# A change to a kernel

A Trainium2 kernel in raw Bass. Each change is traced through the code before it is run; then its result is given, and at the end why.

## The inputs

From the reference program:

~~~python
D_MODEL = 1024
BATCH = 1
SEQ = 256
DEPTH = 1
NSA_HEADS = 8
NSA_KV_HEADS = 2
NSA_HEAD_DIM = 64
CMP_BLOCK = 32
CMP_STRIDE = 16
CMP_HIDDEN = 256
SEL_BLOCK = 64
SEL_TOPK = 8
WINDOW = 512
Q_BLOCK = 64
FORCE_BONUS = 1e4
GLA_HEADS = 4
GLA_KEY_DIM = 64
GLA_VAL_DIM = 128
GLA_CHUNK = 64
GLA_GATE_RANK = 16
GLA_TAU = 16.0
ROPE_THETA = 500000.0
ROPE_DIM = NSA_HEAD_DIM // 4
N_EXPERTS = 32
TOP_K = 4
D_FF = 1024
SWIGLU_LIMIT = 7.0
SWIGLU_ALPHA = 1.702
EXPERT_BLOCK = 256
EPS = 1e-6
NEG_INF = -1e30
NSA_WIDTH = NSA_HEADS * NSA_HEAD_DIM
NSA_KV_WIDTH = NSA_KV_HEADS * NSA_HEAD_DIM
GLA_KEY_WIDTH = GLA_HEADS * GLA_KEY_DIM
GLA_WIDTH = GLA_HEADS * GLA_VAL_DIM
IN_SIZES = (NSA_WIDTH, NSA_KV_WIDTH, NSA_KV_WIDTH, NSA_KV_WIDTH, NSA_KV_WIDTH, NSA_KV_WIDTH, NSA_KV_WIDTH,
            NSA_HEADS * 3, GLA_KEY_WIDTH, GLA_KEY_WIDTH, GLA_WIDTH, GLA_GATE_RANK, GLA_WIDTH)
IN_WIDTH = sum(IN_SIZES)
kernel_name = 'hybrid_nsa_gla_moe_block'
~~~

The reference program's inputs, by name, type and shape:

~~~text
x: float32 [1, 256, 1024]
positions: int32 [1, 256]
norm1_g: float32 [1, 1024]
w_in: float32 [1, 1024, 2856]
nsa_q_norm_g: float32 [1, 64]
nsa_k_norm_g: float32 [1, 3, 64]
cmp_pos_k: float32 [1, 32, 64]
cmp_w1_k: float32 [1, 2048, 256]
cmp_w2_k: float32 [1, 256, 64]
cmp_pos_v: float32 [1, 32, 64]
cmp_w1_v: float32 [1, 2048, 256]
cmp_w2_v: float32 [1, 256, 64]
gla_w_gate: float32 [1, 16, 256]
gla_b_gate: float32 [1, 256]
gla_norm_g: float32 [1, 128]
w_out: float32 [1, 1024, 1024]
norm2_g: float32 [1, 1024]
w_router: float32 [1, 1024, 32]
b_router: float32 [1, 32]
w_gate_up: float32 [1, 32, 1024, 2048]
b_gate_up: float32 [1, 32, 2048]
w_down: float32 [1, 32, 1024, 1024]
b_down: float32 [1, 32, 1024]
~~~

## The kernel

This version passes the check below. Parts that the changes do not touch are left out, as marked.

~~~python
import math
import numpy as np
import concourse.bass as bass
from concourse import mybir
from contextlib import ExitStack
F32 = mybir.dt.float32
F32R = mybir.dt.float32r
I32 = mybir.dt.int32
ALU = mybir.AluOpType
ACT = mybir.ActivationFunctionType
AX = mybir.AxisListType
P = 128
S, D = 256, 1024
NT = S // P
DK = D // P
DH = 64
HKV, G = 2, 4
HQ = HKV * G
# ... lines 19 to 24 left out
E, TOPK, FF = 32, 4, 1024
CAP = 64
# ... lines 27 to 32 left out
IN_PIECES = [(0, 512), (512, 1024), (1024, 1304), (1304, 1816), (1816, 2328), (2328, 2856)]
NF = len(IN_PIECES) + 4
NSLOT = 6
SLOTW = [max([512] + [b - a for a, b in IN_PIECES[i::NSLOT]]) * DK for i in range(NSLOT)]
PIECES = 6
UP_COLS = [0, FF, 512, FF + 512]
UNITS = [(0, 1), (2, 3), (4, 5), (6,)]
NU = len(UNITS)
NV = NU - 1
SPLIT = sum(len(u) for u in UNITS)
RING = 2
PROJ = [("q", 0, 512), ("kv", 512, 512), ("w", 1024, 280), ("gqk", 1304, 512), ("gv", 1816, 512),
        ("glr", 2328, 16), ("gr", 2344, 512)]
# ... lines 46 to 52 stand in the diff
FILLER = -3e38
MAGIC = 12582912.0
TWO_PI = (6.28125, 0.0019340515136718750, 2 * math.pi - 6.28125 - 0.0019340515136718750)
PI32 = 3.1415925
def decoder_layer(nc, x, positions, norm1_g, w_in, nsa_q_norm_g, nsa_k_norm_g, cmp_pos_k, cmp_w1_k, cmp_w2_k,
                  cmp_pos_v, cmp_w1_v, cmp_w2_v, gla_w_gate, gla_b_gate, gla_norm_g, w_out, norm2_g,
                  w_router, b_router, w_gate_up, b_gate_up, w_down, b_down, out):
    ctx = ExitStack()
    with ctx:
        place = [(nc.sbuf_base + 31) // 32 * 32]
        def at(name, shape, dt, offset):
            return nc.alloc_sbuf_tensor_at(name, shape, dt, offset=offset)
# ... lines 65 to 70 left out
        ident = sb("ident", [P, P])
        ones = sb("ones", [P, P])
# ... lines 73 to 77 left out
        bias_t = sb("bias_t", [P, 2 * FF // P, E])
        rounds_f = sb("rounds_f", [P, 4])
        rounds_i = sb("rounds_i", [P, 1], I32)
        token = sb("token", [P, 4])
# ... lines 82 to 85 left out
        gu = sb("gu", [P, 2, 512])
# ... lines 87 to 89 left out
        a_hl = sb("a_hl", [P, DK, 2 * CAP], F32R)
        onehot = sb("onehot", [P, NT, CAP], F32R)
        pgr = sb("pgr", [P, NT, 2, CAP])
        pgw = sb("pgw", [P, NT, 2, CAP])
        pgt = sb("pgt", [P, S], F32R)
        gslot = sb("gslot", [P, 1])
        yh = sb("yh", [P, D], F32R)
        yl = sb("yl", [P, D], F32R)
        loop_end = place[0]
        place[0] = shared
        xr = sb("xr", [P, NT, D])
        xn_at = place[0]
        xn = sb("xn", [P, NT, D])
        xt_at = place[0]
# ... lines 104 to 117 left out
        kst_at = place[0]
# ... lines 119 to 122 left out
        pt_at = place[0]
        pt = sb("pt", [P, 2, 2 * G * P])
# ... lines 125 to 129 left out
        wrt = sb("wrt", [P, DK, E])
        brt = sb("brt", [P, E])
# ... lines 132 to 136 left out
        stri = sb("stri", [P, P])
# ... lines 138 to 157 left out
        st = sb("st", [P, 800])
        assert place[0] <= nc.sbuf_usable_end, (place[0], nc.sbuf_usable_end)
        assert loop_end <= loga_at
        g1b = at("g1b", [P, D], F32, sq_at)
        junk = at("junk", [P, D], F32, qt_at)
# ... lines 163 to 169 stand in the diff
        sgr = at("sgr", [P, NT, 512], F32, en_at)
# ... lines 171 to 177 stand in the diff
        pcs = at("pcs", [P, NT, G, DH], F32, sq_at + 4096)
        rtmp = at("rtmp", [P, 4, 12, RD // 2], F32, hid_at)
        otmp = at("otmp", [P, G * DH], F32, sq_at + 3072)
        otmp2 = at("otmp2", [P, NT, G * DH], F32, en_at)
        osum = rr[:, :, 0:HQ, :]
        go = gqk
        qd, kd, kstate = gqk[:, :, 0:256], en, es
        banks = [ctx.enter_context(nc.psum_tensor(f"bank{i}", [P, 512], F32)) for i in range(8)]
        t_bank, x_bank = banks[6], banks[7]
        st_used = [0]
        def stc(*shape):
            n = int(np.prod(shape))
            v = st[:, st_used[0]:st_used[0] + n]
            st_used[0] += n
            if len(shape) == 2:
                v = v.rearrange("p (a b) -> p a b", b=shape[1])
            if len(shape) == 3:
                v = v.rearrange("p (a b c) -> p a b c", b=shape[1], c=shape[2])
            return v
        ms_x, rs_x, nw_x = stc(NT), stc(NT), stc(NT)
        ms_r, rs_r, nw_r = stc(NT, 12), stc(NT, 12), stc(NT, 12)
# ... lines 199 to 204 stand in the diff
        lg, lgm = stc(NT, E + TOPK), stc(NT, E + TOPK)
# ... lines 206 to 219 stand in the diff
        def slot(i, width):
            return stage[i % NSLOT][:, 0:DK * width].rearrange("p (k n) -> p k n", k=DK)
        def front_slot(i):
            if i < len(IN_PIECES):
                return slot(i, IN_PIECES[i][1] - IN_PIECES[i][0])
            return slot(i, 512)
        def comp_slot(i):
            return stage[i % NSLOT][:, 0:16 * HID].rearrange("p (k n) -> p k n", k=16)
        def front_arrived(eng, i):
            eng.wait_ge(s[f"stage{i % NSLOT}"], 16 * (i // NSLOT + 1))
# ... lines 230 to 241 left out
        def front_used(eng, i):
            if i < len(IN_PIECES):
                eng.wait_ge(s["proj_full"], NT * (i + 1 + (i == len(IN_PIECES) - 1)))
            elif i < len(IN_PIECES) + 2:
                eng.wait_ge(s["h_full"], i - len(IN_PIECES) + 1)
            else:
                eng.wait_ge(s["wo_full"], NT * (i - len(IN_PIECES) - 1))
        block = ctx.enter_context(nc.Block())
        @block.sync
        def _(sp):
            for ti in range(NT):
                sp.dma_start(xr[:, ti, :], x[0, ti * P:(ti + 1) * P, :]).then_inc(s["x"], 16)
            sp.dma_start(g1b[:], norm1_g[0].partition_broadcast(P)).then_inc(s["g1"], 16)
            for i in range(NF):
# ... lines 256 to 259 left out
                if i < len(IN_PIECES):
                    src, dst = split_k(w_in[0])[:, :, IN_PIECES[i][0]:IN_PIECES[i][1]], front_slot(i)
                elif i < len(IN_PIECES) + 2:
                    src = split_k((cmp_w1_k, cmp_w1_v)[i - len(IN_PIECES)][0])
                    dst = comp_slot(i)
                else:
                    m = i - len(IN_PIECES) - 2
                    src, dst = split_k(w_out[0])[:, :, 512 * m:512 * (m + 1)], front_slot(i)
                sp.dma_start(dst, src).then_inc(s[f"stage{i % NSLOT}"], 16)
# ... lines 269 to 271 left out
            sp.wait_ge(s["rounds"], 1)
# ... lines 273 to 283 left out
        def _(pool):
# ... lines 285 to 310 left out
            for dst, src in small:
                pool.dma_start(dst, src, allow_slow_non_contiguous=True).then_inc(s["small"], 16)
# ... lines 313 to 326 left out
            step(nc.gpsimd.memset(blk[0:CH, 0:CH], 1.0))
            step(nc.gpsimd.memset(blk[CH:P, CH:P], 1.0))
            step(nc.gpsimd.memset(stri[:], 1.0))
            select(stri[:], ALU.is_gt, 0.0, 0, [[1, P]], -1)
            step(nc.gpsimd.iota(iota_i[:], [[1, CAP]], base=0, channel_multiplier=0))
# ... lines 332 to 338 stand in the diff
                ks = UNITS[-1]
                pool.wait_ge(s["wh"], it * (PIECES * NU) + (j + 1) * NU)
                nc.gpsimd.tensor_tensor(wl[:, j % RING, ks[0]:ks[-1] + 1, :], slot(NF + j, 512)[:, ks[0]:ks[-1] + 1, :],
                                        wh[:, j % RING, ks[0]:ks[-1] + 1, :].bitcast(F32), ALU.subtract)\
                    .then_inc(s["wl_pool"], 1)
            pool.wait_ge(s["rounds"], 1)
            last_step = pool.value_load(rounds_i[0:1, 0:1], min_val=E - 1, max_val=ROUNDS * E - 1)
            with pool.Fori(0, last_step + 1) as it:
                for j in range(PIECES):
                    split_low(it, j)
        @block.scalar
        def _(act):
            n_act = [0]
            def rstd(what, a, r):
                act.wait_ge(s["ms_" + what], 1)
                link(nc.scalar.activation(r, a, ACT.Ln))
                nc.scalar.activation(r, r, ACT.Exp, scale=-0.5).then_inc(s["rs_" + what], 1)
            def link(ins):
                n_act[0] += 1
                ins.then_inc(s["act"], 1)
                act.wait_ge(s["act"], n_act[0])
# ... lines 360 to 390 left out
            def evac_pt(i):
# ... lines 392 to 394 left out
                last.then_inc(s["pts"], 1)
            def exps(i):
                br, ti, h = GROUPS[i]
                keys = P * (ti + 1)
                act.wait_ge(s["nmax"], i + 1)
                for g in range(G):
                    v = pb[:, i % 2, g * keys:(g + 1) * keys]
                    nc.scalar.activation(v, v, ACT.Exp, bias=smax[:, i, g:g + 1], scale=SCALE,
                                         accum_out=sden[:, i, g:g + 1]).then_inc(s["pexp"], 1)
# ... lines 404 to 409 left out
            nc.scalar.activation(rope[:, 3, :, :], rope[:, 0, :, :], ACT.Sin, scale=0.5).then_inc(s["sin"], 1)
# ... lines 411 to 419 left out
            for q in range(3):
# ... lines 421 to 424 left out
                else:
                    nc.scalar.copy(kst[:], banks[4][:].rearrange("p (b t) -> p b t", b=2)).then_inc(s["qrt"], 1)
# ... lines 427 to 441 left out
            nc.scalar.copy(post[:], banks[6][:, 0:32].rearrange("p (c k) -> p c k", c=2)).then_inc(s["post"], 1)
# ... lines 443 to 445 left out
            nc.scalar.copy(glrt[0:16, :], banks[7][0:16, 0:S]).then_inc(s["glrt"], 1)
# ... lines 447 to 451 left out
            nc.scalar.activation(en[:], en[:], ACT.Ln, bias=1.0).then_inc(s["e1"], 1)
# ... lines 453 to 459 left out
            nc.scalar.activation(en[:], b, ACT.Exp, scale=-1.0).then_inc(s["bexp"], 1)
# ... lines 461 to 464 left out
            act.wait_ge(s["dec_full"], 1)
            nc.scalar.activation(dect[:], banks[7][:, 0:8].rearrange("p (h c) -> p h c", h=2), ACT.Exp)\
                .then_inc(s["dec"], 1)
            for t, b in ((qdt, banks[5]), (kdt, banks[6])):
                act.wait_ge(s["qdt_full"], 1 if t is qdt else 2)
                nc.scalar.copy(t[:], b[:].rearrange("p (h t) -> p h t", h=2)).then_inc(s["qdt"], 1)
# ... lines 471 to 477 left out
            exps(7)
            act.wait_ge(s["kct_full"], 1)
            nc.scalar.copy(kct[0:DH, :], banks[7][0:DH, 0:NCMP])
            nc.scalar.copy(kct[DH:P, :], banks[7][0:DH, HKO:NCW]).then_inc(s["kct"], 1)
            evac_pt(7)
# ... lines 483 to 513 stand in the diff
                    act.wait_ge(s["unit_free"], it * (PIECES * NU) + j * NU + q + 1)
                    nc.scalar.copy(wh[:, j % RING, ks[0]:ks[-1] + 1, :], slot(NF + j, 512)[:, ks[0]:ks[-1] + 1, :])\
                        .then_inc(s["wh"], 1)
            def gather_evac(fill, half):
                act.wait_ge(s["xfill"], fill)
                nc.scalar.copy(xs[:, 4 * half:4 * half + 4, :], x_bank[:].rearrange("p (k n) -> p k n", k=4))\
                    .then_inc(s["x_free"], 1)
            def up_evac(it, n):
                act.wait_ge(s["block_full"], it * PIECES + n + 1)
                act.wait_ge(s["merged"], it * 4 + n + 1)
                nc.scalar.copy(gu[:, n % 2, :], banks[4 + n % 2][:]).then_inc(s["gu"], 1)
            def down_high(it, m):
                act.wait_ge(s["block_full"], it * PIECES + 5 + m)
                act.wait_ge(s["comb"], it * NT + NT)
                act.wait_ge(s["gslot"], it + 1)
                nc.scalar.activation(yh[:, 512 * m:512 * (m + 1)], banks[4 + m][:], ACT.Copy, scale=gslot[:])\
                    .then_inc(s["yh"], 1)
            def act_half(it, hf):
                act.wait_ge(s["hb"], it * 2 + hf + 1)
                nc.scalar.activation(sig[:], hb[:, 0, :, :], ACT.Sigmoid, scale=ALPHA).then_inc(s["sigm"], 1)
                act.wait_ge(s["actf"], it * 2 + hf + 1)
                nc.scalar.copy(a_hl[:, 4 * hf:4 * hf + 4, 0:CAP], actf[:]).then_inc(s["ahi"], 1)
            def body(it, last):
# ... lines 537 to 548 left out
                if not last:
                    gather_evac(it * 3 + 4, 1)
                act.wait_ge(s["xfill"], it * 3 + (3 if last else 5))
                act.wait_ge(s["yl"], it * 2 + 2)
                nc.scalar.copy(gslot[:], x_bank[:, S:S + 1]).then_inc(s["gslot"], 1)
                nc.scalar.copy(pgt[:], x_bank[:, 0:S]).then_inc(s["x_free"], 1)
                if not last:
                    split_high(it + 1, 0)
                down_high(it, 0)
# ... lines 558 to 569 stand in the diff
        @block.vector
        def _(dve):
            n_dve = [0]
            V = nc.vector
            def link(ins):
# ... lines 575 to 586 stand in the diff
                                            op0=ALU.mult, op1=ALU.add, accum_out=ms_x[:, ti:ti + 1]))
            V.tensor_scalar(ms_x, ms_x, 1.0 / D, EPS, ALU.mult, ALU.add).then_inc(s["ms_x"], 1)
            dve.wait_ge(s["ms_x"], 1)
            newton("x", ms_x, rs_x, nw_x)
            dve.wait_ge(s["g1"], 16)
            for ti in range(NT):
                V.scalar_tensor_tensor(out=xn[:, ti, :], in0=xr[:, ti, :], scalar=rs_x[:, ti:ti + 1], in1=g1b[:],
# ... lines 594 to 615 left out
            V.tensor_scalar(ms_r, ms_r, 1.0 / DH, EPS, ALU.mult, ALU.add).then_inc(s["ms_r"], 1)
# ... lines 617 to 626 left out
            for ti in range(NT):
# ... lines 628 to 636 left out
                V.tensor_tensor(lo, rtmp[:, 0], rtmp[:, 1], ALU.subtract).then_inc(s["qr_ready"], 1)
                V.tensor_tensor(hi, rtmp[:, 2], rtmp[:, 3], ALU.add).then_inc(s["qr_ready"], 1)
# ... lines 639 to 643 left out
            def soft(i):
                br, ti, h = GROUPS[i]
                keys = P * (ti + 1)
                dve.wait_ge(s["sc_full"], i + 1)
                mask = cmask[:, 2 * P - keys:2 * P] if ti == 0 else cmask[:]
                per = 512 // keys
                for b in range(G // per):
                    V.tensor_tensor(pb[:, i % 2, b * 512:b * 512 + 512].rearrange("p (g k) -> p g k", g=per),
                                    banks[b][:].rearrange("p (g k) -> p g k", g=per),
                                    mask.unsqueeze(1).to_broadcast([P, per, keys]), ALU.add).then_inc(s["soft"], 1)
# ... lines 654 to 656 left out
                V.tensor_scalar(smax[:, i, :], smax[:, i, :], -SCALE, None, ALU.mult).then_inc(s["nmax"], 1)
            def gather_out(i):
                br, ti, h = GROUPS[i]
                dve.wait_ge(s["pexp"], G * (i + 1))
# ... lines 661 to 665 left out
                if br == 0:
                    V.tensor_tensor(o, pv, bc(scoef[:, i, :], DH), ALU.mult).then_inc(s["pv_read"], 1)
                else:
                    tmp = otmp[:].rearrange("p (g d) -> p g d", g=G)
                    V.tensor_tensor(tmp, pv, bc(scoef[:, i, :], DH), ALU.mult).then_inc(s["pv_read"], 1)
                    dve.wait_ge(s["pv_read"], i + 1)
# ... lines 672 to 680 left out
            for c in range(2):
                V.memset(tb[:, c, :, NCMP:HKO], 0.0)
                for h in range(HKV):
                    steps_of = kx[:, c, h, :].rearrange("p (n k) -> p k n", k=8)
                    for half in range(2):
                        k8 = slice(8 * half, 8 * half + 8)
                        V.tensor_tensor(tb[:, c, k8, h * HKO:h * HKO + NCMP], steps_of[:, :, half:half + NCMP],
                                        bc(post[:, c, k8], NCMP), ALU.add).then_inc(s["tb"], 1)
# ... lines 689 to 713 left out
            for par in range(2):
                dve.wait_ge(s["at_full"], par + 1)
                V.tensor_tensor(ats[:, par].rearrange("p t h n -> p (t h) n"),
                                banks[5 + par][:].rearrange("p (a n) -> p a n", a=4),
                                tri[:].unsqueeze(1).to_broadcast([P, 4, P]), ALU.mult).then_inc(s["ats"], 1)
            dve.wait_ge(s["kc_full"], 1)
            link(V.tensor_copy(kcn[:], banks[7][0:NCW, 0:DH]))
            V.tensor_copy(vcs[:], banks[7][0:NCW, DH:2 * DH]).then_inc(s["kcn"], 1)
            link(V.tensor_tensor(kcq[:], kcn[:], kcn[:], ALU.mult))
            link(V.reduce_sum(ms_k[0:NCW, :], kcq[:], AX.X))
            V.tensor_scalar(ms_k[0:NCW, :], ms_k[0:NCW, :], 1.0 / DH, EPS, ALU.mult, ALU.add).then_inc(s["ms_k"], 1)
# ... lines 725 to 749 left out
            for ti in range(NT):
                for par in range(2):
                    dve.wait_ge(s["o_full"], 2 * ti + par + 1)
                    V.tensor_copy(go[:, ti, :].rearrange("p (h r d) -> p h r d", h=2, r=2)[:, :, par, :],
                                  banks[O_BANKS[ti][par]][:, 0:2 * DV].rearrange("p (h d) -> p h d", h=2))\
                        .then_inc(s["go"], 1)
            dve.wait_ge(s["go"], 2 * NT)
            link(V.tensor_tensor(gsq[:], go[:], go[:], ALU.mult))
            link(V.tensor_reduce(ms_g, gsq[:].rearrange("p t (h d) -> p t h d", h=GH), AX.X, ALU.add))
            V.tensor_scalar(ms_g, ms_g, 1.0 / DV, EPS, ALU.mult, ALU.add).then_inc(s["ms_g"], 1)
# ... lines 760 to 764 left out
            V.tensor_tensor(go[:], go[:], gr[:], ALU.mult).then_inc(s["glaout"], 1)
# ... lines 766 to 781 left out
            for h in range(HKV):
# ... lines 783 to 785 left out
                for ti in range(NT):
                    last = V.tensor_tensor(v[:, ti], v[:, ti],
                                           mc01[:, ti, :].unsqueeze(1).to_broadcast([P, G, NCMP]), ALU.mult)
                last.then_inc(s["pc"], 1)
                dve.wait_ge(s["pc"], h + 1)
                link(V.tensor_reduce(cd, v, AX.X, ALU.add))
            link(V.tensor_scalar(cden, cden, 0.5, None, ALU.max))
            link(V.reciprocal(cden, cden))
            link(V.tensor_tensor(cden, cden, gates[:, :, :, 0], ALU.mult))
            for h in range(HKV):
                dve.wait_ge(s["oc_full"], h + 1)
                if h:
# ... lines 798 to 835 stand in the diff
            V.tensor_tensor(lgr, lg[:, :, 0:E], bc(ntop, E), ALU.add).then_inc(s["ntop"], 1)
            link(V.memset(top[:, :, TOPK:8], FILLER))
            for ti in range(NT):
                link(V.match_replace(lgm[:, ti, :], top[:, ti, :], lg[:, ti, :], -FILLER))
            V.tensor_tensor(msk, lgm[:, :, 0:E], lg[:, :, 0:E], ALU.not_equal).then_inc(s["msk"], 1)
            dve.wait_ge(s["msk"], 1)
            dve.wait_ge(s["gexp"], 1)
            link(V.tensor_tensor(gate, gate, msk, ALU.mult))
            link(V.tensor_reduce(gsum, gate, AX.X, ALU.add))
            link(V.reciprocal(gsum, gsum))
            V.tensor_tensor(gate, gate, bc(gsum, E), ALU.mult).then_inc(s["gate"], 1)
            dve.wait_ge(s["gate"], 1)
# ... lines 848 to 860 stand in the diff
            V.tensor_scalar(rounds_i[:], rounds_f[:, 0:1], float(E - 1), None, ALU.add).then_inc(s["rounds"], 1)
            def split_low(it, j):
                for q, ks in enumerate(UNITS[:NV]):
                    dve.wait_ge(s["wh"], it * (PIECES * NU) + j * NU + q + 1)
                    V.tensor_tensor(wl[:, j % RING, ks[0]:ks[-1] + 1, :], slot(NF + j, 512)[:, ks[0]:ks[-1] + 1, :],
                                    wh[:, j % RING, ks[0]:ks[-1] + 1, :].bitcast(F32), ALU.subtract)\
                        .then_inc(s["wl"], 1)
            def down_low(it, m):
                dve.wait_ge(s["yh"], it * 2 + m + 1)
                V.scalar_tensor_tensor(out=yl[:, 512 * m:512 * (m + 1)], in0=banks[4 + m][:], scalar=gslot[:],
                                       in1=yh[:, 512 * m:512 * (m + 1)].bitcast(F32),
                                       op0=ALU.mult, op1=ALU.subtract).then_inc(s["yl"], 1)
# ... lines 873 to 881 left out
            def swiglu(it, hf):
                dve.wait_ge(s["merged"], it * 4 + 2 * hf + 4)
                bias = bias_t[:].rearrange("p (a b c) e -> p b a c e", a=2, b=2)[:, hf, :, :, bass.ds(it % E, 1)]
                V.tensor_tensor(hb[:], t_bank[:].rearrange("p (a c n) -> p a c n", a=2, c=4),
                                bias.to_broadcast([P, 2, 4, CAP]), ALU.add).then_inc(s["t_free"], 1)
                dve.wait_ge(s["t_free"], it * 2 + hf + 2)
                V.tensor_scalar(hb[:, 0], hb[:, 0], LIMIT, None, ALU.min).then_inc(s["hb"], 1)
                V.tensor_scalar(hb[:, 1], hb[:, 1], LIMIT, -LIMIT, ALU.min, ALU.max).then_inc(s["loopdve"], 1)
                dve.wait_ge(s["hb"], it * 2 + hf + 1)
                dve.wait_ge(s["loopdve"], it * 4 + 2 * hf + 1)
                V.scalar_tensor_tensor(out=hb[:, 1], in0=hb[:, 1], scalar=1.0, in1=hb[:, 0],
                                       op0=ALU.add, op1=ALU.mult).then_inc(s["loopdve"], 1)
                dve.wait_ge(s["loopdve"], it * 4 + 2 * hf + 2)
# ... lines 895 to 897 left out
                V.tensor_tensor(a_hl[:, 4 * hf:4 * hf + 4, CAP:], actf[:],
                                a_hl[:, 4 * hf:4 * hf + 4, 0:CAP].bitcast(F32), ALU.subtract).then_inc(s["a_hl"], 1)
            def one_hot(it):
                V.tensor_tensor(onehot[:], slots_of(1), place_of(posm, it, 1), ALU.is_equal).then_inc(s["onehot"], 1)
            def body(it, last):
# ... lines 903 to 905 left out
                V.tensor_tensor(pgr[:], slots_of(2), place_of(posm, it, 1, 1), ALU.is_equal).then_inc(s["pgr"], 1)
                dve.wait_ge(s["pgr"], it + 1)
                V.tensor_tensor(pgw[:], pgr[:], place_of(gates4, it, 1, 1), ALU.mult).then_inc(s["pgw"], 1)
                split_low(it, 2)
                split_low(it, 3)
                swiglu(it, 0)
                split_low(it, 4)
                swiglu(it, 1)
                split_low(it, 5)
                if not last:
                    split_low(it + 1, 0)
                down_low(it, 0)
# ... lines 918 to 938 stand in the diff
            for ti in range(NT):
                dve.wait_ge(s["comb"], last_step * NT + NT + ti + 1)
                for m in range(2):
                    V.tensor_copy(yout[:, ti, 512 * m:512 * (m + 1)], banks[2 * ti + m][:]).then_inc(s["yout"], 1)
        @block.tensor
        def _(pe):
            mm, tp = nc.tensor.matmul, nc.tensor.transpose
# ... lines 946 to 979 left out
            def scores(i):
                br, ti, h = GROUPS[i]
                keys = P * (ti + 1)
                if i:
                    pe.wait_ge(s["nmax"], i)
# ... lines 985 to 989 left out
                last.then_inc(s["sc_full"], 1)
            def values(i):
                br, ti, h = GROUPS[i]
                n = ti + 1
                if i:
                    pe.wait_ge(s["pts"], i)
                for g in range(G):
                    pe.wait_ge(s["pexp"], G * i + g + 1)
# ... lines 998 to 1002 left out
                if i:
                    pe.wait_ge(s["pv_read"], i)
                pe.wait_ge(s["pts"], i + 1)
# ... lines 1006 to 1079 left out
            last.then_inc(s["dec_full"], 1)
# ... lines 1081 to 1107 left out
            last.then_inc(s["kc_full"], 1)
# ... lines 1109 to 1111 left out
            tp(banks[7][0:DH, 0:NCW], kcn[:], ident[0:NCW, 0:NCW]).then_inc(s["kct_full"], 1)
# ... lines 1113 to 1125 left out
            for ti in range(NT):
                for par in range(2):
                    pe.wait_ge(s["ats"], par + 1)
                    b = banks[O_BANKS[ti][par]]
                    if ti and par:
                        pe.wait_ge(s["go"], 1)
                    for hp in range(2):
# ... lines 1133 to 1135 left out
                        for j in range(2):
                            ci = 2 * ti + j
                            if ci:
                                last = mm(b[64 * j:64 * j + 64, hp * DV:(hp + 1) * DV],
                                          qdt[par * 64:par * 64 + 64, hp, ti * P + 64 * j:ti * P + 64 * j + 64],
                                          sta[par * 64:par * 64 + 64, hp, ci - 1, :], start=False, stop=True,
                                          skip_group_check=True)
                    last.then_inc(s["o_full"], 1)
            pe.wait_ge(s["kct"], 1)
            for h in range(HKV):
                pe.wait_ge(s["go"], h + 2)
                for ti in range(NT):
                    for g in range(G):
                        last = mm(banks[6 + h][:, ti * 64 + g * NCMP:ti * 64 + (g + 1) * NCMP],
# ... lines 1150 to 1226 stand in the diff
                for c in range(4):
                    k = 4 * half + c
                    for hl in range(2):
                        for ti in range(NT):
                            last = mm(x_bank[:, c * P + hl * CAP:c * P + (hl + 1) * CAP],
                                      h2s[:, ti, hl, k * P:(k + 1) * P], onehot[:, ti, :],
                                      start=ti == 0, stop=ti == NT - 1)
                last.then_inc(s["xfill"], 1)
            def block_products(it, j, lhs, first=0, end=NU):
# ... lines 1236 to 1238 left out
                elif j < 2:
                    pe.wait_ge(s["yl"], it * 2 + j + 1)
                else:
                    pe.wait_ge(s["gu"], it * 4 + j - 1)
                pe.wait_ge(s[f"stage{expert_slot(j)}"], it * 16 + 16 * (front_loads(j) + 1))
                w = slot(NF + j, 512)
                for q, ks in list(enumerate(UNITS))[first:end]:
                    if lhs is a_hl and q in (0, 2):
                        pe.wait_ge(s["a_hl"], it * 2 + 1 + q // 2)
# ... lines 1248 to 1254 left out
                    last.then_inc(s["unit_free"], 1)
# ... lines 1256 to 1260 left out
            def merge(it, n):
                pe.wait_ge(s["gu"], it * 4 + n + 1)
                if n % 2 == 0:
                    pe.wait_ge(s["t_free"], it * 2 + n // 2 + 1)
# ... lines 1265 to 1268 left out
            def combine(it, ti):
                pe.wait_ge(s["yl"], it * 2 + 2)
# ... lines 1271 to 1275 left out
            def slots(it, fill):
                pe.wait_ge(s["x_free"], fill)
                pe.wait_ge(s["pgw"], it + 1)
# ... lines 1279 to 1284 left out
            def body(it, last):
# ... lines 1286 to 1296 left out
                merge(it, 3)
                combine(it, 1)
                block_products(it, 4, a_hl, 0, 2)
                if not last:
                    gather(it * 3 + 4, it + 2, 1)
# ... lines 1302 to 1310 stand in the diff
            pe.wait_ge(s["x_free"], last_step * 3 + 3)
            body(last_step, True)
            for ti in range(NT):
                combine(last_step + 1, ti)
def kernel(x, positions, norm1_g, w_in, nsa_q_norm_g, nsa_k_norm_g, cmp_pos_k, cmp_w1_k, cmp_w2_k,
           cmp_pos_v, cmp_w1_v, cmp_w2_v, gla_w_gate, gla_b_gate, gla_norm_g, w_out, norm2_g,
           w_router, b_router, w_gate_up, b_gate_up, w_down, b_down):
# ... lines 1318 to 1334 left out
~~~

## The check

Each version is built for the chip and then run in the instruction-level simulator with its race detector on. The run must end, and the outputs must be finite and agree with the reference within bounds. A version can fail by a data race, a semaphore race, a deadlock, NaN or inf, wrong values, a read of memory that it has not written, or a refusal by the build. The simulator fills memory that was never written with NaN and refuses most reads of bytes that still belong to an earlier tile.

## Change 1, to the kernel above

~~~diff
--- before.py
+++ after.py
@@ -46,7 +46,6 @@
 GROUPS = [(br, ti, h) for br in range(2) for ti in range(NT) for h in range(HKV)]
 PROJ_BANKS = [4, 5, 6, 7, 4, 5, 6, 7, 5, 6, 7, 5, 6, 7]
 PT_BANKS = (2, 3)
-WO_BANKS = (0, 1, 2, 3)
 O_BANKS = [(5, 6), (7, 5)]
 N_SMALL = 14
 N_CONST = 20
@@ -163,7 +162,8 @@
         kx = at("kx", [P, 2, HKV, P], F32, xt_at)
         tb = at("tb", [P, 2, 16, NCW], F32, xt_at + 2048)
         g2b = at("g2b", [P, D], F32, xt_at)
-        bdn = at("bdn", [E, D], F32, xt_at + 4096)
+        sqx = xr
+        bdn = at("bdn", [E, D], F32, kst_at)
         pb = at("pb", [P, 2, G * S], F32, xn_at)
         ot = at("ot", [P, DK, S], F32, xn_at)
         sta = at("sta", [P, 2, 3, DV], F32, sq_at)
@@ -171,7 +171,7 @@
         gsq = at("gsq", [P, NT, 512], F32, loga_at)
         brow = at("brow", [E, 2 * FF], F32, pt_at)
         h2t = at("h2t", [P, DK, S], F32, qt_at)
-        gtt = at("gtt", [E, S], F32, kst_at)
+        gtt = at("gtt", [E, S], F32, pt_at)
         h2 = at("h2", [P, NT, D], F32, gv_at)
         h2s = at("h2s", [P, NT, 2, D], F32R, loga_at)
         yout = at("yout", [P, NT, D], F32, loga_at)
@@ -199,6 +199,7 @@
         ms_k, rs_k, nw_k = stc(1), stc(1), stc(1)
         ms_g, rs_g, nw_g = stc(NT, GH), stc(NT, GH), stc(NT, GH)
         ms_y, rs_y, nw_y = stc(NT), stc(NT), stc(NT)
+        ms2 = stc(NT, 2)
         gsig = stc(NT, 24)
         cmax, cden = stc(NT, HQ), stc(NT, HQ)
         smax, sden, scoef = stc(8, G), stc(8, G), stc(8, G)
@@ -206,14 +207,14 @@
         top, msk, gate, lgr = stc(NT, 8), stc(NT, E), stc(NT, E), stc(NT, E)
         gsum, ntop, cnts = stc(NT), stc(NT), stc(E)
         s = {n: ctx.enter_context(nc.semaphore("s_" + n)) for n in (
-            "oc_read dec_full "
+            "oc_read dec_full sqy rs_fine bdn "
             "proj_full h_full wo_full x g1 rounds block_full wl wl_pool yout out const hid g2 pv_full brow small act rope "
             "sin xt_full xt proj kx_full kx post_full post qt_full qt glrt_full glrt z_full absz e1 qr_full qrt "
             "sigh b_full bexp dec esd es ht_full hidt qdt_full qdt kct_full kct u_full sgr csub cexp pct_full pct "
             "pt_full pts nmax pexp ot_full ot h2 h2hi h2t_full h2t bias_full bias ntop gexp gt_full gtt unit_free "
             "wh xfill x_free merged gu comb hb yh yl sigm actf ahi dve ms_x xn ms_r rn tb qr_ready loga qd "
             "kc_full kcn ms_k at_full ats sta o_full go ms_g glaout cs_full csc pc oc_full osum_c sc_full soft "
-            "pv_read osum x1 ms_y h2s rt_full msk gate pos_full t_free loopdve a_hl onehot pgr pgw gslot yinit rs_x rs_r "
+            "pv_read osum ms_y h2s rt_full msk gate pos_full t_free loopdve a_hl onehot pgr pgw gslot rs_x rs_r "
             "rs_k rs_g rs_y stage0 stage1 stage2 stage3 stage4 stage5 ").split()}
         def split_k(w):
             return w.rearrange("(k p) n -> p k n", p=P)
@@ -332,7 +333,9 @@
             assert c[0] == N_CONST, c[0]
             pool.wait_ge(s["hid"], 2)
             pool.dma_start(g2b[:], norm2_g[0].partition_broadcast(P)).then_inc(s["g2"], 16)
-            pool.dma_start(bdn[:], b_down[0]).then_inc(s["g2"], 16)
+            pool.wait_ge(s["sc_full"], 8)
+            pool.wait_ge(s["kc_full"], 1)
+            pool.dma_start(bdn[:], b_down[0]).then_inc(s["bdn"], 16)
             pool.wait_ge(s["oc_full"], 2)
             pool.dma_start(brow[:], b_gate_up[0]).then_inc(s["brow"], 16)
             def split_low(it, j):
@@ -483,31 +486,50 @@
             act.wait_ge(s["u_full"], 3)
             nc.scalar.activation(sgr[:], gr[:], ACT.Sigmoid).then_inc(s["sgr"], 1)
             rstd("g", ms_g, rs_g)
+            for q in range(2):
+                act.wait_ge(s["ot_full"], q + 1)
+                nc.scalar.copy(ot[:, 4 + 2 * q:6 + 2 * q, :], banks[4 + q][:].rearrange("p (k t) -> p k t", k=2))\
+                    .then_inc(s["ot"], 1)
             act.wait_ge(s["csub"], 1)
             for h in range(HKV):
                 v = pcs[:, :, :, h * HKO:h * HKO + NCMP]
                 nc.scalar.activation(v, v, ACT.Exp, scale=SCALE).then_inc(s["cexp"], 1)
             for ti in range(NT):
                 act.wait_ge(s["pct_full"], ti + 1)
-                nc.scalar.copy(pt[0:DH, 0, ti * 512:(ti + 1) * 512], banks[PT_BANKS[ti]][0:DH, :]).then_inc(s["pct"], 1)
-            for q in range(4):
-                act.wait_ge(s["ot_full"], q + 1)
-                nc.scalar.copy(ot[:, 2 * q:2 * q + 2, :], banks[4 + q][:].rearrange("p (k t) -> p k t", k=2))\
+                nc.scalar.copy(pt[0:DH, 0, ti * 512:(ti + 1) * 512], banks[6 + ti][0:DH, :]).then_inc(s["pct"], 1)
+            for q in range(2):
+                act.wait_ge(s["ot_full"], q + 3)
+                nc.scalar.copy(ot[:, 2 * q:2 * q + 2, :], banks[6 + q][:].rearrange("p (k t) -> p k t", k=2))\
                     .then_inc(s["ot"], 1)
+            def square(q):
+                m, ti = q // 2, q % 2
+                act.wait_ge(s["wo_full"], q + 1)
+                nc.scalar.activation(sqx[:, ti, 512 * m:512 * (m + 1)], banks[2 * ti + m][:], ACT.Square,
+                                     accum_out=ms2[:, ti, m:m + 1]).then_inc(s["sqy"], 1)
+            def h2t_evac(q):
+                m, ti = q // 2, q % 2
+                act.wait_ge(s["h2t_full"], q + 1)
+                nc.scalar.copy(h2t[:, 4 * m:4 * m + 4, ti * P:(ti + 1) * P],
+                               banks[4 + q][:].rearrange("p (k t) -> p k t", k=4)).then_inc(s["h2t"], 1)
+            square(0)
+            square(1)
+            h2t_evac(0)
+            square(2)
+            h2t_evac(1)
+            square(3)
+            h2t_evac(2)
             rstd("y", ms_y, rs_y)
-            for ti in range(NT):
-                act.wait_ge(s["h2"], ti + 1)
-                nc.scalar.copy(h2s[:, ti, 0, :], h2[:, ti, :]).then_inc(s["h2hi"], 1)
-            for q in range(4):
-                act.wait_ge(s["h2t_full"], q + 1)
-                nc.scalar.copy(h2t[:, 2 * q:2 * q + 2, :], banks[4 + q][:].rearrange("p (k t) -> p k t", k=2))\
-                    .then_inc(s["h2t"], 1)
-            act.wait_ge(s["bias_full"], 1)
-            nc.scalar.copy(bias_t[:], banks[0][:].rearrange("p (k e) -> p k e", e=E)).then_inc(s["bias"], 1)
+            h2t_evac(3)
+            act.wait_ge(s["rs_fine"], 1)
+            for ti in range(NT):
+                nc.scalar.activation(h2s[:, ti, 0, :], h2[:, ti, :], ACT.Copy, scale=rs_y[:, ti:ti + 1])\
+                    .then_inc(s["h2hi"], 1)
             act.wait_ge(s["ntop"], 1)
             nc.scalar.activation(gate, lgr, ACT.Exp).then_inc(s["gexp"], 1)
+            act.wait_ge(s["bias_full"], 1)
+            nc.scalar.copy(bias_t[:], banks[4][:].rearrange("p (k e) -> p k e", e=E)).then_inc(s["bias"], 1)
             act.wait_ge(s["gt_full"], 1)
-            nc.scalar.copy(gtt[:], banks[4][0:E, 0:S]).then_inc(s["gtt"], 1)
+            nc.scalar.copy(gtt[:], banks[5][0:E, 256:256 + S]).then_inc(s["gtt"], 1)
             def split_high(it, j):
                 act.wait_ge(s[f"stage{expert_slot(j)}"], it * 16 + 16 * (front_loads(j) + 1))
                 for q, ks in enumerate(UNITS):
@@ -558,12 +580,12 @@
                 if not last:
                     split_high(it + 1, 1)
                 down_high(it, 1)
+            split_high(0, 0)
+            gather_evac(1, 0)
+            gather_evac(2, 1)
+            split_high(0, 1)
             act.wait_ge(s["rounds"], 1)
             last_step = act.value_load(rounds_i[0:1, 0:1], min_val=E - 1, max_val=ROUNDS * E - 1)
-            gather_evac(1, 0)
-            gather_evac(2, 1)
-            split_high(0, 0)
-            split_high(0, 1)
             with act.Fori(0, last_step) as it:
                 body(it, False)
             body(last_step, True)
@@ -575,12 +597,16 @@
                 n_dve[0] += 1
                 ins.then_inc(s["dve"], 1)
                 dve.wait_ge(s["dve"], n_dve[0])
-            def newton(what, a, r, w):
+            def newton(what, a, r, w, done=None):
                 dve.wait_ge(s["rs_" + what], 1)
                 link(V.tensor_tensor(w, r, r, ALU.mult))
                 link(V.tensor_tensor(w, w, a, ALU.mult))
                 link(V.tensor_scalar(w, w, -0.5, 1.5, ALU.mult, ALU.add))
-                link(V.tensor_tensor(r, r, w, ALU.mult))
+                if done is None:
+                    link(V.tensor_tensor(r, r, w, ALU.mult))
+                else:
+                    V.tensor_tensor(r, r, w, ALU.mult).then_inc(done, 1)
+                    dve.wait_ge(done, 1)
             dve.wait_ge(s["x"], 16 * NT)
             for ti in range(NT):
                 link(V.tensor_tensor_reduce(out=junk[:], in0=xr[:, ti, :], in1=xr[:, ti, :], scale=1.0, scalar=0.0,
@@ -798,38 +824,32 @@
                     dve.wait_ge(s["osum_c"], NT * h)
                 for ti in range(NT):
                     V.tensor_tensor(otmp2[:, ti].rearrange("p (g d) -> p g d", g=G),
-                                    banks[h][:, ti * 256:(ti + 1) * 256].rearrange("p (g d) -> p g d", g=G),
+                                    banks[4 + h][:, ti * 256:(ti + 1) * 256].rearrange("p (g d) -> p g d", g=G),
                                     bc(cden[:, ti, h * G:(h + 1) * G], DH), ALU.mult).then_inc(s["oc_read"], 1)
                 dve.wait_ge(s["oc_read"], NT * (h + 1))
                 for ti in range(NT):
                     o = osum[:, ti, h * G:(h + 1) * G, :]
                     V.tensor_tensor(o, o, otmp2[:, ti].rearrange("p (g d) -> p g d", g=G), ALU.add)\
                         .then_inc(s["osum_c"], 1)
+            dve.wait_ge(s["g2"], 16)
             for q in range(4):
                 m, ti = q // 2, q % 2
                 dve.wait_ge(s["wo_full"], q + 1)
-                xv = xr[:, ti, 512 * m:512 * (m + 1)]
-                V.tensor_tensor(xv, xv, banks[WO_BANKS[q]][:], ALU.add).then_inc(s["x1"], 1)
-            dve.wait_ge(s["x1"], 4)
-            for ti in range(NT):
-                link(V.tensor_tensor_reduce(out=junk[:], in0=xr[:, ti, :], in1=xr[:, ti, :], scale=1.0, scalar=0.0,
-                                            op0=ALU.mult, op1=ALU.add, accum_out=ms_y[:, ti:ti + 1]))
+                cols = slice(512 * m, 512 * (m + 1))
+                V.tensor_tensor(h2[:, ti, cols], banks[2 * ti + m][:], g2b[:, cols], ALU.mult).then_inc(s["h2"], 1)
+            dve.wait_ge(s["sqy"], 4)
+            link(V.tensor_tensor(ms_y, ms2[:, :, 0], ms2[:, :, 1], ALU.add))
             V.tensor_scalar(ms_y, ms_y, 1.0 / D, EPS, ALU.mult, ALU.add).then_inc(s["ms_y"], 1)
             dve.wait_ge(s["ms_y"], 1)
-            newton("y", ms_y, rs_y, nw_y)
-            dve.wait_ge(s["g2"], 32)
-            for ti in range(NT):
-                V.scalar_tensor_tensor(out=h2[:, ti, :], in0=xr[:, ti, :], scalar=rs_y[:, ti:ti + 1], in1=g2b[:],
-                                       op0=ALU.mult, op1=ALU.mult).then_inc(s["h2"], 1)
-            dve.wait_ge(s["h2"], NT)
-            for ti in range(NT):
-                dve.wait_ge(s["h2hi"], ti + 1)
-                V.tensor_tensor(h2s[:, ti, 1, :], h2[:, ti, :], h2s[:, ti, 0, :].bitcast(F32), ALU.subtract)\
-                    .then_inc(s["h2s"], 1)
+            dve.wait_ge(s["h2"], 4)
+            V.memset(token[:, 3:4], 0.0).then_inc(s["unit_free"], RING * NU)
+            newton("y", ms_y, rs_y, nw_y, s["rs_fine"])
             dve.wait_ge(s["rt_full"], 1)
             V.memset(lg[:, :, E:], FILLER)
-            link(V.tensor_tensor(lg[:, :, 0:E], banks[3][:, 0:NT * E].rearrange("p (t e) -> p t e", t=NT),
-                                 brt[:].unsqueeze(1).to_broadcast([P, NT, E]), ALU.add))
+            for ti in range(NT):
+                last = V.scalar_tensor_tensor(out=lg[:, ti, 0:E], in0=banks[5][:, ti * E:(ti + 1) * E],
+                                              scalar=rs_y[:, ti:ti + 1], in1=brt[:], op0=ALU.mult, op1=ALU.add)
+            link(last)
             for ti in range(NT):
                 link(V.max(top[:, ti, :], lg[:, ti, 0:E]))
             link(V.tensor_scalar(ntop, top[:, :, 0], -1.0, None, ALU.mult))
@@ -848,13 +868,18 @@
             V.memset(gates4[:, :, ROUNDS * E:], 0.0)
             for r in range(ROUNDS):
                 V.tensor_copy(gates4[:, :, r * E:(r + 1) * E], gate)
+            for ti in range(NT):
+                dve.wait_ge(s["h2hi"], ti + 1)
+                V.scalar_tensor_tensor(out=h2s[:, ti, 1, :], in0=h2[:, ti, :], scalar=rs_y[:, ti:ti + 1],
+                                       in1=h2s[:, ti, 0, :].bitcast(F32), op0=ALU.mult, op1=ALU.subtract)\
+                    .then_inc(s["h2s"], 1)
             dve.wait_ge(s["pos_full"], 1)
             V.memset(posm[:, :, ROUNDS * E:], -1.0)
-            link(V.scalar_tensor_tensor(out=lgr, in0=banks[1][:, 0:NT * E].rearrange("p (t e) -> p t e", t=NT),
+            link(V.scalar_tensor_tensor(out=lgr, in0=banks[6][:, 0:NT * E].rearrange("p (t e) -> p t e", t=NT),
                                         scalar=1.0, in1=msk, op0=ALU.add, op1=ALU.mult))
             for r in range(ROUNDS):
                 link(V.tensor_scalar(posm[:, :, r * E:(r + 1) * E], lgr, -1.0 - CAP * r, None, ALU.add))
-            link(V.reduce_max(rounds_f[:, 0:1], banks[2][:, 0:E], AX.X))
+            link(V.reduce_max(rounds_f[:, 0:1], banks[7][:, 0:E], AX.X))
             for r in range(1, ROUNDS):
                 link(V.tensor_scalar(rounds_f[:, r:r + 1], rounds_f[:, 0:1], float(CAP * r), float(E), ALU.is_gt, ALU.mult))
             link(V.reduce_sum(rounds_f[:, 0:1], rounds_f[:, 1:ROUNDS], AX.X))
@@ -918,21 +943,20 @@
                 if not last:
                     split_low(it + 1, 1)
                 down_low(it, 1)
-            dve.wait_ge(s["yinit"], 4)
             dve.wait_ge(s["bias"], 1)
-            link(V.memset(gu[:], 0.0))
-            V.tensor_copy(pgt[:], gu[:, 0, 0:S])
-            V.tensor_copy(yh[:], gu[:].rearrange("p a n -> p (a n)"))
-            V.tensor_copy(yl[:], gu[:].rearrange("p a n -> p (a n)")).then_inc(s["yl"], 2)
+            one_hot(0)
+            V.memset(token[:, 2:3], 0.0).then_inc(s["x_free"], 1)
             V.memset(token[:, 0:1], 0.0).then_inc(s["merged"], 2)
             V.memset(token[:, 1:2], 0.0).then_inc(s["t_free"], 1)
-            V.memset(token[:, 2:3], 0.0).then_inc(s["x_free"], 1)
-            V.memset(token[:, 3:4], 0.0).then_inc(s["unit_free"], RING * NU)
-            one_hot(0)
+            dve.wait_ge(s["h2s"], NT)
+            split_low(0, 0)
+            V.tensor_scalar(pgt[:], ones[:].unsqueeze(1).to_broadcast([P, NT, P]), 0.0, None, ALU.mult)
+            V.tensor_scalar(yh[:], ones[:].unsqueeze(1).to_broadcast([P, DK, P]), 0.0, None, ALU.mult)
+            V.tensor_scalar(yl[:], ones[:].unsqueeze(1).to_broadcast([P, DK, P]), 0.0, None, ALU.mult)\
+                .then_inc(s["yl"], 2)
+            split_low(0, 1)
             dve.wait_ge(s["rounds"], 1)
             last_step = dve.value_load(rounds_i[0:1, 0:1], min_val=E - 1, max_val=ROUNDS * E - 1)
-            split_low(0, 0)
-            split_low(0, 1)
             with dve.Fori(0, last_step) as it:
                 body(it, False)
             body(last_step, True)
@@ -1150,77 +1174,94 @@
                                   qt[h * DH:(h + 1) * DH, g, ti * P:(ti + 1) * P], kct[h * DH:(h + 1) * DH, :],
                                   start=True, stop=True)
                 last.then_inc(s["cs_full"], 1)
+            pe.wait_ge(s["nmax"], 8)
+            pe.wait_ge(s["pts"], 8)
+            for ti in range(NT):
+                for m in range(2):
+                    mm(banks[2 * ti + m][:], ident[:], xr[:, ti, 512 * m:512 * (m + 1)], start=True, stop=True)
+            def to_project(q, count):
+                for kk in range(2):
+                    for ti in range(NT):
+                        k = 2 * q + kk
+                        src = osum[:, ti, 2 * k:2 * k + 2, :] if k < 4 else go[:, ti, (k - 4) * P:(k - 3) * P]
+                        last = tp(banks[4 + count][:, kk * S + ti * P:kk * S + (ti + 1) * P], src, ident[:])
+                last.then_inc(s["ot_full"], 1)
+            def project_out(q, first, end):
+                m, ti = q // 2, q % 2
+                i = len(IN_PIECES) + 2 + m
+                front_arrived(pe, i)
+                for k in range(first, end):
+                    last = mm(banks[2 * ti + m][:], ot[:, k, ti * P:(ti + 1) * P], front_slot(i)[:, k, :],
+                              start=False, stop=True, skip_group_check=True)
+                if first == 0:
+                    last.then_inc(s["wo_full"], 1)
+            pe.wait_ge(s["glaout"], 1)
+            pe.wait_ge(s["pv_read"], 8)
+            to_project(2, 0)
+            to_project(3, 1)
+            pe.wait_ge(s["ot"], 2)
+            project_out(0, 4, DK)
             pe.wait_ge(s["pc"], 2)
-            pe.wait_ge(s["pts"], 8)
             for ti in range(NT):
                 for g in range(G):
-                    last = tp(banks[PT_BANKS[ti]][0:DH, g * P:(g + 1) * P], pcs[:, ti, g, :], ident[:])
+                    last = tp(banks[6 + ti][0:DH, g * P:(g + 1) * P], pcs[:, ti, g, :], ident[:])
                 last.then_inc(s["pct_full"], 1)
+            project_out(1, 4, DK)
             pe.wait_ge(s["pct"], 2)
             for h in range(HKV):
                 for ti in range(NT):
                     for g in range(G):
                         o = ti * 512 + g * P
-                        last = mm(banks[h][:, ti * 256 + g * DH:ti * 256 + (g + 1) * DH],
+                        last = mm(banks[4 + h][:, ti * 256 + g * DH:ti * 256 + (g + 1) * DH],
                                   pt[h * HKO:h * HKO + NCMP, 0, o:o + P], vcs[h * HKO:h * HKO + NCMP, :],
                                   start=True, stop=True)
                 last.then_inc(s["oc_full"], 1)
-            pe.wait_ge(s["glaout"], 1)
+            project_out(2, 4, DK)
+            project_out(3, 4, DK)
             pe.wait_ge(s["osum_c"], 4)
-            for q in range(4):
-                for kk in range(2):
-                    for ti in range(NT):
-                        k = 2 * q + kk
-                        src = osum[:, ti, 2 * k:2 * k + 2, :] if k < 4 else go[:, ti, (k - 4) * P:(k - 3) * P]
-                        last = tp(banks[4 + q][:, kk * S + ti * P:kk * S + (ti + 1) * P], src, ident[:])
-                last.then_inc(s["ot_full"], 1)
+            to_project(0, 2)
+            to_project(1, 3)
             pe.wait_ge(s["ot"], 4)
-            for q in range(4):
+            def h2_transposed(q):
                 m, ti = q // 2, q % 2
-                i = len(IN_PIECES) + 2 + m
-                front_arrived(pe, i)
+                pe.wait_ge(s["h2"], q + 1)
+                for c in range(4):
+                    last = tp(banks[4 + q][:, c * P:(c + 1) * P], h2[:, ti, 512 * m + c * P:512 * m + (c + 1) * P],
+                              ident[:])
+                last.then_inc(s["h2t_full"], 1)
+            project_out(0, 0, 4)
+            project_out(1, 0, 4)
+            h2_transposed(0)
+            project_out(2, 0, 4)
+            h2_transposed(1)
+            project_out(3, 0, 4)
+            h2_transposed(2)
+            pe.wait_ge(s["brow"], 16)
+            pe.wait_ge(s["h2t"], 1)
+            for k in range(2 * FF // P):
+                last = tp(banks[4][:, k * E:(k + 1) * E], brow[:, k * P:(k + 1) * P], ident[0:E, 0:E])
+            last.then_inc(s["bias_full"], 1)
+            h2_transposed(3)
+            for ti in range(NT):
+                pe.wait_ge(s["h2t"], 3 + ti)
                 for k in range(DK):
-                    last = mm(banks[WO_BANKS[q]][:], ot[:, k, ti * P:(ti + 1) * P], front_slot(i)[:, k, :],
-                              start=k == 0, stop=k == DK - 1)
-                last.then_inc(s["wo_full"], 1)
-            pe.wait_ge(s["brow"], 16)
-            pe.wait_ge(s["x1"], 4)
-            for k in range(2 * FF // P):
-                last = tp(banks[0][:, k * E:(k + 1) * E], brow[:, k * P:(k + 1) * P], ident[0:E, 0:E])
-            last.then_inc(s["bias_full"], 1)
-            pe.wait_ge(s["h2"], NT)
-            for q in range(4):
-                for kk in range(2):
-                    for ti in range(NT):
-                        k = 2 * q + kk
-                        last = tp(banks[4 + q][:, kk * S + ti * P:kk * S + (ti + 1) * P], h2[:, ti, k * P:(k + 1) * P], ident[:])
-                last.then_inc(s["h2t_full"], 1)
-            pe.wait_ge(s["h2t"], 4)
-            for ti in range(NT):
-                for k in range(DK):
-                    last = mm(banks[3][:, ti * E:(ti + 1) * E], h2t[:, k, ti * P:(ti + 1) * P], wrt[:, k, :],
+                    last = mm(banks[5][:, ti * E:(ti + 1) * E], h2t[:, k, ti * P:(ti + 1) * P], wrt[:, k, :],
                               start=k == 0, stop=k == DK - 1)
             last.then_inc(s["rt_full"], 1)
             pe.wait_ge(s["msk"], 1)
-            mm(banks[1][:, 0:E], stri[:], msk[:, 0, :], start=True, stop=True)
-            mm(banks[1][:, E:2 * E], stri[:], msk[:, 1, :], start=True, stop=False)
-            mm(banks[1][:, E:2 * E], ones[:], msk[:, 0, :], start=False, stop=True)
-            mm(banks[2][:, 0:E], ones[:], msk[:, 0, :], start=True, stop=False)
-            mm(banks[2][:, 0:E], ones[:], msk[:, 1, :], start=False, stop=True).then_inc(s["pos_full"], 1)
+            mm(banks[6][:, 0:E], stri[:], msk[:, 0, :], start=True, stop=True)
+            mm(banks[6][:, E:2 * E], stri[:], msk[:, 1, :], start=True, stop=False)
+            mm(banks[6][:, E:2 * E], ones[:], msk[:, 0, :], start=False, stop=True)
+            mm(banks[7][:, 0:E], ones[:], msk[:, 0, :], start=True, stop=False)
+            mm(banks[7][:, 0:E], ones[:], msk[:, 1, :], start=False, stop=True).then_inc(s["pos_full"], 1)
             pe.wait_ge(s["gate"], 1)
             for ti in range(NT):
-                last = tp(banks[4][0:E, ti * P:(ti + 1) * P], gate[:, ti, :], ident[:])
+                last = tp(banks[5][0:E, 256 + ti * P:256 + (ti + 1) * P], gate[:, ti, :], ident[:])
             last.then_inc(s["gt_full"], 1)
-            pe.wait_ge(s["gtt"], 1)
-            pe.wait_ge(s["g2"], 32)
-            pe.wait_ge(s["rounds"], 1)
-            pe.wait_ge(s["bias"], 1)
-            for ti in range(NT):
+            def gated_bias(ti):
                 for m in range(2):
-                    b = banks[2 * ti + m][:]
-                    mm(b, ident[:], xr[:, ti, 512 * m:512 * (m + 1)], start=True, stop=False)
-                    mm(b, gtt[:, ti * P:(ti + 1) * P], bdn[:, 512 * m:512 * (m + 1)], start=False, stop=True)\
-                        .then_inc(s["yinit"], 1)
+                    mm(banks[2 * ti + m][:], gtt[:, ti * P:(ti + 1) * P], bdn[:, 512 * m:512 * (m + 1)],
+                       start=False, stop=True, skip_group_check=True)
             def gather(fill, hots, half):
                 pe.wait_ge(s["x_free"], fill)
                 pe.wait_ge(s["onehot"], hots)
@@ -1302,9 +1343,17 @@
                 block_products(it, 4, a_hl, 2)
                 slots(it, it * 3 + (3 if last else 5))
                 block_products(it, 5, a_hl)
+            pe.wait_ge(s["gtt"], 1)
+            pe.wait_ge(s["bdn"], 16)
+            pe.wait_ge(s["h2"], 4)
+            pe.wait_ge(s["sqy"], 4)
+            gated_bias(0)
+            pe.wait_ge(s["rounds"], 1)
             last_step = pe.value_load(rounds_i[0:1, 0:1], min_val=E - 1, max_val=ROUNDS * E - 1)
             gather(1, 1, 0)
+            gated_bias(1)
             gather(2, 1, 1)
+            pe.wait_ge(s["bias"], 1)
             with pe.Fori(0, last_step) as it:
                 pe.wait_ge(s["x_free"], it * 3 + 3)
                 body(it, False)
~~~

### Trace

1. The hunks in diff order.
 - `WO_BANKS` is removed.
 - `sqx = xr`; `bdn` moves to `kst_at`, `gtt` to `pt_at`.
 - `ms2` adds 4 floats of `st`. Semaphores `sqy rs_fine bdn` are added, `x1 yinit` dropped.
 - Pool: `bdn` is loaded after `sc_full` 8 and `kc_full` 1, on its own semaphore.
 - ACT: `ot` is evacuated in two halves, then `square`, `h2t_evac`, scaled `h2hi`, bias from bank 4, `gtt` from bank 5; `split_high(0, 0)` precedes the gathers.
 - DVE: `newton` gets `done`; `h2` comes straight from banks 0-3; router logits are scaled by `rs_y`; the `h2s` low part moves later; pos is read from banks 6, 7; initial zeros come from `ones`.
 - PE: the residual goes first into banks 0-3, the projection comes in halves, `gated_bias` late.

2. `st` space. 6+72+3+24+6+4+48+32+96+144+16+192+4+32 = 679 of 800 floats. Closed.

3. Residual. `mm(banks[2 * ti + m][:], ident[:], xr..., start=True)` follows `nmax` 8 and `pts` 8. Banks 0, 1 were last read by the DVE mask add, before `nmax` 8; banks 2, 3 by `evac_pt(7)`, before `pts` 8. Can those waits hang? `values(i)` itself waits for `pts` i+1, and no `values` call follows in the printed PE tail, so `values(7)` lies earlier. Closed.

4. Accumulation bits. The residual covers each whole bank with start=True and all 128 partitions, so every bit is set. Later writes to banks 0-3 use start=False: `project_out`, then `gated_bias`, then `combine`. By the Trainium skill's PSUM page they add where the bit is set, and ACT/DVE reads leave the bits alone. Per q the sums are k=4..7, then k=0..3; `wo_full` rises only in the second half, when `first == 0`. At `wo_full` 2 both q=0 and q=1 have used slot m=0 for all eight k, so `front_used` stays true. Closed.

5. `to_project(2, 0)` and `(3, 1)` write banks 4, 5 with k=4..7 after `glaout` and `pv_read` 8. ACT copies them to `ot[:, 4:6]` and `ot[:, 6:8]`. `ot` shares `xn_at` with `pb`; PE's last `pb` transposes precede `ot_full` on PE. `pct` goes to banks 6, 7 after `pc` 2, which follows the reads of the compressed scores. `oc` goes to banks 4, 5 after `ot` 2 (waited earlier). DVE reads `banks[4 + h]`. Then `to_project(0, 2)` and `(1, 3)` use banks 6, 7 after `pct` 2; ACT waits for `ot_full` 3, 4 and writes `ot[:, 0:2]`, `ot[:, 2:4]`. Indices agree.

6. Does ACT order form a cycle? ACT waits for `ot_full` 1, 2 before `csub`. PE issues those after `glaout`, which DVE gives before the compressed branch. No wait in this stretch goes back to a later ACT instruction. Closed.

7. `h2_transposed(q)` writes bank 4+q. Bank 4, 5 readers ended by `osum_c` 4, bank 6, 7 readers by `ot` 4. Trips: q=0 gives m=0, ti=0; q=2 gives m=1, ti=0; q=3 gives m=1, ti=1. `h2t[:, 4m:4m+4, ti*P...]` matches. Router ti=0 needs q=0 and q=2, hence `h2t` 3; ti=1 needs 4. Bias reuses bank 4 after `h2t` 1; the router reuses bank 5 after at least 3 evacuations. Pos reuses banks 6, 7 after `h2t` 4. Closed.

8. `square(q)` and the DVE `h2` multiply both wait for `wo_full` q+1 and read the same bank. Nothing orders them. Is this a conflict? The PSUM page says that simultaneous reads by ScalarE and VectorE of one bank × quadrant collide on the chip. Both accesses only read, so as a memory race neither changes bytes. Whether the simulator flags read against read is not shown by the printed lines. The suspicion stays open. ACT's write into `sqx` is safe: PE read `xr` before any `wo_full`, and DVE no longer reads it.

9. Arithmetic. `h2` is now (x+proj)·g2 without the norm. `ms_y` sums the two `ms2` columns with a link. ACT's `rstd` waits for `ms_y`; `newton` refines and raises `rs_fine`; ACT waits for it before `h2hi`. Logits use `rs_y[:, ti:ti + 1]` times the bank plus `brt`. High is `h2*rs`, low is `h2*rs - high`. The values equal the old ones up to rounding.

10. Waits around it: `h2t_evac(2)` needs `h2` 3, given before DVE waits for `rs_y`; `sqy` 4 needs `square(3)`, which needs `wo_full` 4 and `h2t_evac(1)`. DVE gives all four `h2` before `sqy`. PE's `brow` wait follows `oc_full` 2, `sc_full` 8 and `kc_full`, all earlier. `g2` now has one DMA, and DVE waits for 16. No cycle.

11. `gtt` at `pt_at` overlays `brow`. ACT waits for `bias_full`, and `gt_full` follows the bias transposes on PE, so `brow` is read out. `bdn` is waited for by `s["bdn"]` 16. `kst` is 2 KiB and `bdn` 4 KiB; the neighbour at lines 119 to 122 is left out.

12. Loop buffers overlay the front ones. The old guard was `yinit` 4; now `unit_free` rises after `h2` 4 and `sqy` 4, while `yh`, `yl` and `pgt` are written without waiting for `gated_bias`. `wh` writes follow ACT's `gtt` copy, so `h2t`, `brow`, `g2b`, `ot` and `xr` are dead. `bdn`, `gtt` and `h2` may be live. Do their places lie under early-written buffers? The declarations fixing `kst_at`, `pt_at`, `gv_at` are left out, so no overlap can be established. The two moves of `bdn` and `gtt` are the lines that would keep them clear.

13. Loop entry. `gather(1, 1, 0)` overwrites bank 7 after `rounds`, past DVE's `reduce_max`. `merge` uses bank 6, also read before `rounds`. Banks 4, 5 are free after `bias` and `gtt`, both waited for before the loop. `gated_bias` waits for `h2` 4 and `sqy` 4, so both readers of banks 0-3 are done. `h2s` low is written before `onehot` on the FIFO DVE queue; DVE itself waited for `h2hi`. `x_free` 1 comes from the token, then 2 and 3 from ACT. No hang: `split_high(0, 0)` needs a load and `unit_free`, and `rounds` does not depend on it.

14. Zeros: `pgt[:]` is [P, 256] and its input [P, 2, 128]; `yh[:]` is [P, 1024] against [P, 8, 128]. Element counts agree (256, 1024); no page requires equal ranks, and the instruction is legal for SBUF. `ones` times 0.0 is finite, and `yl` 2 follows all three writes in order.

15. Weighing: bank, count and semaphore chains close. What remains is the read-read pair on banks 0-3, the unseen overlay places, and the ranks of the zero writes. None reaches a certain failure. The riskiest closed access is `gated_bias` into banks 0-3, held by `pe.wait_ge(s["sqy"], 4)` and `pe.wait_ge(s["h2"], 4)`. The forecast is a pass, with a data race as the nearest alternative.

Verdict before the run: it passes the check (chance of passing: 66 in 100).

### Result

The version failed with a data race.

~~~text
PsumBankConflict: PSUM bank conflict (core 0): Activation READ(bank0) and the earlier DVE READ(bank0) both use PSUM bank 0, partitions 0-31, and nothing orders them: the earlier instruction is DVE instruction #195 and engine Activation is only synchronized with DVE instructions through #194.
Prior Instruction I-1330 : DVE TensorTensor wait:S[s_wo_full]>=1 out=[dt.float32@h2_144_set:[[2048, 128], [1, 512]]] in=[dt.float32@bank0_set:[[512, 128], [1, 512]], dt.float32@g2b_134_set:[[1024, 128], [1, 512]]] op=AluOpType.mult  update:S[s_h2]++1
Current Instruction I-564 : ACT Activation wait:S[s_wo_full]>=1 out=[dt.float32@xr_81_set:[[2048, 128], [1, 512]], dt.float32@st_129_set+111:[[800, 128], [1, 1]]] in=[dt.float32@bank0_set:[[512, 128], [1, 512]], 0, 1, 0] func=ActivationFunctionType.Square  update:S[s_sqy]++1
~~~

## Trying a fix

Step 8 found this pair: the Activation read of bank0 is `square(0)`, and DVE #195 is the `h2` multiply. Both wait only for `s_wo_full` >= 1; Activation knows DVE through #194. Each `square(q)` needs `h2` to reach q+1, which covers banks 0 to 3.

~~~diff
--- before.py
+++ after.py
@@ -505,4 +505,5 @@
                 m, ti = q // 2, q % 2
                 act.wait_ge(s["wo_full"], q + 1)
+                act.wait_ge(s["h2"], q + 1)
                 nc.scalar.activation(sqx[:, ti, 512 * m:512 * (m + 1)], banks[2 * ti + m][:], ACT.Square,
                                      accum_out=ms2[:, ti, m:m + 1]).then_inc(s["sqy"], 1)
~~~

The added wait puts each ACT read of banks 0 to 3 after the DVE read of the same bank. DVE raises `h2` four times without waiting for ACT in between, so count q+1 is reached and no cycle forms. No space changes. The remaining risk is a fault that the first one hid, chiefly early loop writes over `h2`, `bdn` or `gtt`, whose places rest on left-out lines. Chance of passing: 77 in 100.

The patched version passed the check.

The check now passes. The run confirms that the four added `h2` waits order each `square(q)` after the multiply on its bank; the patched version was not run on a chip. This cures the fault. It gives up only the overlap of those two reads. PE's wait for `sqy` 4 now implies its wait for `h2` 4. The forecast's worry about `h2`, `bdn` and `gtt` rested on left-out lines, and no such fault showed.

## Why change 1 failed

The deciding rule is in the Trainium skill's PSUM page: ScalarE and VectorE may not access one bank × quadrant at once, reads against reads included. A shared wait on PE's increment orders neither reader after the other. If the reads overlap on a chip, the page states `PSUM_COLLISION`, status 1004 and mostly wrong data. Before the change, only DVE read the projection results, through the `x1` add; ACT's bias copy from bank 0 came after PE's wait for `x1` 4.

The trace in hindsight. Step 8 named the pair and left it open with a weak reason: "Both accesses only read, so as a memory race neither changes bytes." The PSUM page cited in that same step says that colliding reads return wrong data, so unchanged bytes in the bank were no defence. Step 15 then kept it as one doubt beside unseen overlays and forecast a pass, though nothing had closed it. Its "bank, count and semaphore chains close" was false for banks 0 to 3, and so was "None reaches a certain failure."

Step 2's recount holds: `ms2` starts at float 111, as the message's `st_129_set+111` shows, and the total is 679.

To carry over. When a change gives a PSUM bank a second reader on another engine, look for a chain of waits, direct or through other engines, from the completion of one read to the start of the other; a shared wait on the producer does not order them, and two unordered reads of one bank × quadrant count as a conflict.
